# A change to a kernel

A Trainium2 kernel in raw Bass. Each change is traced through the code before it is run; then its result is given, and at the end why.

## The inputs

From the reference program:

~~~python
D_MODEL = 2048
BATCH = 1
SEQ = 128
DEPTH = 2
DEC_BATCH = 1
DEC_SEQ = 256
PAST_LEN = 128
GRID_W = 64
HEAD_DIM = 128
N_Q_HEADS = 12
N_KV_HEADS = 4
Q_PER_KV = N_Q_HEADS // N_KV_HEADS
ATTN_WIDTH = N_Q_HEADS * HEAD_DIM
KV_WIDTH = N_KV_HEADS * HEAD_DIM
WINDOW = 128
BLOCK = 128
ROPE_THETA = 10000.0
FOURIER_GROUPS = 4
FOURIER_WIDTH = D_MODEL // 4
FOURIER_GROUP_DIM = FOURIER_WIDTH // FOURIER_GROUPS
POOL_WINDOWS = (2, 4, 8, 16)
POOL_WIDTH = D_MODEL // 2
POOL_GROUP_DIM = POOL_WIDTH // len(POOL_WINDOWS)
SGU_HEADS = 4
SGU_WIDTH = D_MODEL // 2
SGU_GROUP_DIM = SGU_WIDTH // SGU_HEADS
SGU_CHUNK = 128
MIX_WIDTH = ATTN_WIDTH + FOURIER_WIDTH
IN_WIDTH = 2 * ATTN_WIDTH + 2 * KV_WIDTH + 2 * FOURIER_WIDTH
EVEN_SPLITS = (ATTN_WIDTH, ATTN_WIDTH + KV_WIDTH, ATTN_WIDTH + 2 * KV_WIDTH,
               2 * ATTN_WIDTH + 2 * KV_WIDTH, 2 * ATTN_WIDTH + 2 * KV_WIDTH + FOURIER_WIDTH)
N_ATTN_LAYERS = (DEPTH + 1) // 2
N_POOL_LAYERS = DEPTH // 2
EPS = 1e-6
def setup_inputs(seed: int = 0) -> dict:
    key = jax.random.key(seed)
    ks = jax.random.split(key, 18)
    f32 = jnp.float32
    nrm = lambda k, shp: jax.random.normal(k, shp, f32)
    d_inv = D_MODEL ** -0.5
    return {
        "x_prompt": nrm(ks[0], (BATCH, SEQ, D_MODEL)),
        "x_sample": nrm(ks[1], (DEC_BATCH, DEC_SEQ, D_MODEL)),
        "cache_k": nrm(ks[2], (DEC_BATCH, N_ATTN_LAYERS, PAST_LEN, N_KV_HEADS, HEAD_DIM)),
        "cache_v": nrm(ks[3], (DEC_BATCH, N_ATTN_LAYERS, PAST_LEN, N_KV_HEADS, HEAD_DIM)),
        "c": nrm(ks[4], (DEC_BATCH, D_MODEL)),
        "c_ctx": nrm(ks[5], (D_MODEL,)),
        "w_ada": nrm(ks[6], (DEPTH, D_MODEL, 3 * D_MODEL)) * (0.5 * d_inv),
        "b_ada": nrm(ks[7], (DEPTH, 3 * D_MODEL)) * 0.02,
        "norm_pre": 1.0 + 0.02 * nrm(ks[8], (DEPTH, D_MODEL)),
        "norm_post": 1.0 + 0.02 * nrm(ks[9], (DEPTH, D_MODEL)),
        "w_in": nrm(ks[10], (DEPTH, D_MODEL, IN_WIDTH)) * d_inv,
        "w_out": nrm(ks[11], (DEPTH, MIX_WIDTH, D_MODEL)) * (MIX_WIDTH ** -0.5),
        "attn_sink": 0.5 * nrm(ks[12], (N_ATTN_LAYERS, N_Q_HEADS)),
        "pool_w": nrm(ks[13], (N_POOL_LAYERS, len(POOL_WINDOWS), POOL_GROUP_DIM, POOL_GROUP_DIM)) * (POOL_GROUP_DIM ** -0.5),
        "pool_scale": 1.0 + 0.02 * nrm(ks[14], (N_POOL_LAYERS, POOL_WIDTH)),
        "sgu_norm": 1.0 + 0.02 * nrm(ks[15], (N_POOL_LAYERS, SGU_WIDTH)),
        "sgu_w": nrm(ks[16], (N_POOL_LAYERS, SGU_HEADS, SGU_CHUNK, SGU_CHUNK)) * (SGU_CHUNK ** -0.5),
        "sgu_b": 1.0 + 0.02 * nrm(ks[17], (N_POOL_LAYERS, SGU_HEADS, SGU_CHUNK)),
    }
def setup_inputs(seed=0):
    import zlib
    import numpy as np
    out = dict(_drawn_inputs(seed))
    spreads = {}
    factors = {'norm_pre': 2.951,
     'norm_post': 6.972,
     'attn_sink': 64.0,
     'pool_scale': 64.0,
     'sgu_norm': 58.352,
     'sgu_b': 61.271,
     'cache_k': 8.0,
     'cache_v': 8.0}
    for name, (base, spread) in spreads.items():
        noise = np.random.default_rng([zlib.crc32(name.encode()), seed]).standard_normal(out[name].shape)
        drawn = base * np.exp(spread * noise) if base else spread * noise
        out[name] = __import__('jax').numpy.asarray(drawn.astype(out[name].dtype))
    for name, factor in factors.items():
        out[name] = (out[name] * factor).astype(out[name].dtype)
    return out
~~~

## The kernel

This version passes the check below. Parts that the changes do not touch are left out, as marked.

~~~python
from contextlib import ExitStack
import concourse.bass as bass
from concourse import mybir
F32 = mybir.dt.float32
F32R = mybir.dt.float32r
BF16 = mybir.dt.bfloat16
ALU = mybir.AluOpType
ACT = mybir.ActivationFunctionType
AX = mybir.AxisListType
P = 128
D = 2048
TOKS = 3
NT = TOKS * P
KT = D // P
CW = 512
PIECES = 4
PIECE = D // PIECES
HEADS, KV_HEADS, HD = 12, 4, 128
Q_PER_KV = HEADS // KV_HEADS
ATT = HEADS * HD
EPS = 1e-6
SCALE = HD ** -0.5
WINDOWS = (2, 4, 8, 16)
GROUP = 256
HALF_F = P + 1
IN_CHUNKS = [
# ... lines 27 to 31 left out
N_IN = len(IN_CHUNKS[0])
N_OUT = D // CW
PER_LAYER = N_IN + N_OUT
CHUNKS = [(layer, kind, col) for layer in range(2)
          for kind, col in IN_CHUNKS[layer] + [("out", CW * j) for j in range(N_OUT)]]
NTH = [sum(x[:2] == CHUNKS[c][:2] for x in CHUNKS[:c]) for c in range(len(CHUNKS))]
ROPED = {"k": 0, "q": 1}
GATED = {"ga": 0, "gb": ATT, "gc": 0, "gd": 1024}
L1 = PER_LAYER
LAST = (L1 - 1, 2 * L1 - 1)
TILE_KS = 6
TILE_ORDER = (1, 2, 0)
PLACE = {t: n for n, t in enumerate(TILE_ORDER)}
FINAL = TILE_ORDER[-1]
DIAG_KS = 4
SPLIT_KS = 3
SHIFT_COL, SCALE_COL, GATE_COL = 0, 1, 2
BLOCKS = [(0, GATE_COL), (1, SCALE_COL), (1, SHIFT_COL), (1, GATE_COL)]
GATE_BLOCK = (0, 3)
SCALE_BLOCK, SHIFT_BLOCK = 1, 2
BIAS_ROW = {m: m for m in range(4)}
WEIGHT_ROW = {SCALE_BLOCK: 4, GATE_BLOCK[0]: 5, GATE_BLOCK[1]: 6}
GROUPS = 4
HALF_K = D // 2
WRING = 3
RAW = 4
FIRST_RAW = 3
EXTRA_AT = 6
def first_slot(n):
    return n % FIRST_RAW if n < EXTRA_AT else (FIRST_RAW + n - EXTRA_AT) % (FIRST_RAW + 1)
def first_turn(n):
    return sum(first_slot(i) == first_slot(n) for i in range(n + 1))
FIRST = 3
GATE_AT = [(FIRST, s) for s in (10, 12, 14)]
GATE_AT += [(FIRST + 1, s) for s in (2, 4, 8, 10, 12, 14)] + [(FIRST + 2, s) for s in (4, 8, 10, 12, 14)]
GATE_AT += [(c, s) for c in range(FIRST + 3, FIRST + 6) for s in range(4, KT, 2)]
SHIFT_AT = [(FIRST + 6, 3 + 17 * n // 10) for n in range(2 * KT)]
DOT_BLOCKS = [(GATE_BLOCK[0], GATE_AT), (SHIFT_BLOCK, SHIFT_AT)]
DOT_TILES = [(m, j) for m, _ in DOT_BLOCKS for j in range(KT)]
NTH_TILE = {x: n for n, x in enumerate(DOT_TILES)}
DOT_SLOTS = 2
LATE_LOADS = KT
KEPT, SPILLED = 0, (1, 2)
ROUNDS = KT // 2
STAGES = [[0], [1]] + [[2 * r, 2 * r + 1] for r in range(1, ROUNDS)]
STAGE_OF = {k: b for b, ks in enumerate(STAGES) for k in ks}
SLOTS = [2 * len(ks) for ks in STAGES]
PAIR = [len(ks) for ks in STAGES]
def round_order(r):
    return (2, 0, 1) if r % 2 == 0 else (1, 0, 2)
OPENING = [(2, 0), (0, 0), (2, 1), (0, 1), (1, 0), (1, 1)]
OPENING += [(c, 2 * r + i) for r in range(1, ROUNDS) for c in round_order(r) for i in range(2)]
HALVES = [(c, r) for r in range(ROUNDS) for c in round_order(r)]
HALVES += [(c, h) for c in range(FIRST, len(CHUNKS)) for h in range(KT // 2)]
NTH_HALF = {ch: n for n, ch in enumerate(HALVES)}
UNITS = [[(c, h)] for c, h in HALVES if c < FIRST]
UNITS += [[(c, h), (c, h + 1)] for c, h in HALVES if c >= FIRST and h % 2 == 0]
NTH_UNIT = {ch: n for n, unit in enumerate(UNITS) for ch in unit}
STAYS = []
for c_, k_ in OPENING:
    if c_ in SPILLED:
# ... lines 93 to 96 left out
NTH_STAY = {(c, k): n for n, (c, a, b) in enumerate(STAYS) for k in range(a, b + 1)}
def bank_set(c):
    return (c > 0) if c < FIRST else (c + 1) % 2
def head_units():
    return [(g, t, h) for g in range(HEADS // 4) for t in range(TOKS) for h in range(4)]
def timetable():
    at = {}
    def put(c, s, *entry):
        c, s = c + s // KT, s % KT
        at.setdefault(("at", c, s), []).append(entry)
    def pre(c, *entry):
        at.setdefault(("pre", c), []).append(entry)
    def first(n, *entry):
        put(*OPENING[n], *entry)
# ... lines 111 to 141 left out
    after = [NTH_HALF[L1, h] for h in range(2)]
# ... lines 143 to 178 left out
            put(L1, k - 1, "h_a", k + 1)
    put(L1, 0, "xn", 1, 1)
    for k in range(SPLIT_KS, KT):
        put(L1, k - 2 if k < 5 else k - 3, "h", 1, k)
        if k % 4 == 1 and k < 12:
            put(L1, k - 3, "xn", 1, k // 4 + 1)
    turns = []
    for c, (layer, kind, _) in enumerate(CHUNKS):
        nxt = c + 1
        if kind == "out":
            for n in range(2):
                put(c, 3 + n, "gate_y", c, n)
            if c not in LAST:
# ... lines 192 to 209 left out
            if kind in ROPED:
                put(nxt, (step * t + 2) // 2 * 2 + 1, "turn", c, t)
            if kind == "vd":
                put(nxt, step * t + 1, "evac2", c, t)
                put(nxt, step * t + 5, "mix", c, t)
    begin = 4
    for u in range(HEADS * TOKS):
        put(FIRST, begin + 2 * u + 2, "turn_p", u)
        put(FIRST, begin + 2 * u + 3, "pv", u)
    for c_, s_, c, t in turns:
        put(c_, s_, "turn", c, t)
    for u in range(HEADS * TOKS):
        put(FIRST, begin + 2 * u, "scores", u)
    for g in range(HEADS // 4):
        put(FIRST, begin + 2 * (12 * g + 11) + 4, "denominator", g)
    for k in range(8):
        put(8, k, "o", 0, k)
        put(L1 + 5 + k // 4, 6 + k % 4, "o", 1, k)
        for layer in range(2):
# ... lines 229 to 249 left out
    put(L1 + 9, 5, "mods", GATE_BLOCK[1])
    put(10, 5, "mods", SCALE_BLOCK)
    for layer, (c, s) in enumerate(((9, 6), (L1 + 9, 6))):
        put(c, s, "gate_turn", layer)
        put(c, s + 4, "gate_store", layer)
    return at
SIDE = {"first_ada", "first_cols", "h", "h_a", "h_b", "ada", "ada_cols", "gate_turn", "turn", "turn_p", "pv", "scores", "o", "dft_ctx", "dft_lat",
        "dft_ch", "pool", "pool_mix", "mix"}
def places():
    yield ("pre", 0)
    for c, s in OPENING:
        yield ("at", c, s)
    for c in range(FIRST, len(CHUNKS)):
        yield ("pre", c)
        for s in range(KT):
            yield ("at", c, s)
    yield ("pre", len(CHUNKS))
def hybrid_step(nc, x_prompt, x_sample, cond_cols, cond_flat, ada_first, first_cols, ada_tiles, ada_groups, ada_halves,
# ... lines 268 to 286 left out
    def opening_loads():
        yield from (("first_ada", 0, 0), ("first_ada", 0, 1), ("mm", 0), ("mm", 1))
        yield from (("first_ada", 1, 0), ("first_ada", 1, 1), ("mm", 2))
        yield from (("first_ada", 2, 0), ("first_ada", 2, 1), ("mm", 3), ("first_ada", 2, 2), ("first_ada", 2, 3))
        yield from (("mm", 4), ("mm", 5), ("first_ada", 3, 0))
        for b in range(3, len(STAGES)):
            for i in range(1, 4):
                yield ("mm", 3 * (b - 1) + i - 1)
                yield ("first_ada", b, i)
            if b + 1 < len(STAGES):
                yield ("first_ada", b + 1, 0)
# ... lines 298 to 317 left out
    with ExitStack() as ctx:
        place = [(nc.sbuf_base + 63) // 64 * 64]
        def tensor(name, shape, dt=F32, at=None):
            size = 4
            for n in shape:
                size *= n
            if at is None:
                at = place[0]
                place[0] += (size + 31) // 32 * 32
            return nc.alloc_sbuf_tensor_at(name, [P, *shape], dt, offset=at)
# ... lines 328 to 331 left out
        mixed = tensor("mixed", [TOKS, D])
        h_op = tensor("h_op", [2, KT, NT], F32R)
        region = place[0]
        qk_t = tensor("qk_t", [16, NT])
# ... lines 336 to 363 left out
        neg_max = tensor("neg_max", [36])
        row_sum = tensor("row_sum", [36])
# ... lines 366 to 374 left out
        def in_area(name, shape, at):
            return tensor(name, shape, at=area + 4 * at)
        v_nat = in_area("v_nat", [TOKS, CW], 0)
        cache_k_sb = in_area("cache_k_sb", [KV_HEADS, P], 1536)
        cache_v_sb = in_area("cache_v_sb", [CW], 2048)
        rope_sb = in_area("rope_sb", [2, 2, P], 2560)
        mask_sb = in_area("mask_sb", [2, P], 3072)
        probs = in_area("probs", [NT], 3328)
        probs_t = in_area("probs_t", [NT], 3712)
# ... lines 384 to 407 left out
        gate_rows = nc.dram_tensor("gate_rows", (2, 2, D), F32).ap()
        cond_rows = nc.dram_tensor("cond_rows", (2, D), F32).ap()
        dot_slots = [dot_raw, dot_raw2]
        bank = [ctx.enter_context(nc.psum_tensor(f"bank{i}", [P, CW], F32)) for i in range(8)]
        def acc(c, t):
            return bank[3 * bank_set(c) + t]
        def sem(name):
            return ctx.enter_context(nc.semaphore(name))
# ... lines 416 to 424 left out
        attn_in = sem("attn_in")
# ... lines 426 to 481 left out
        dve_own = sem("dve_own")
        def side_bank(e):
            return bank[6 + side_at[e][0]]
        def wait_full(eng, *e):
            eng.wait_ge(side_full[side_at[e][0]], side_at[e][1] + 1)
        def wait_free(eng, *e):
            eng.wait_ge(side_free[side_at[e][0]], side_at[e][1] + 1)
        def filled(ins, e):
            ins.then_inc(side_full[side_at[e][0]], 1)
        def freed(ins, e):
            ins.then_inc(side_free[side_at[e][0]], 1)
        def wait_acc(eng, c, t):
            if CHUNKS[c][1] in ROPED:
                eng.wait_ge(roped_ready, nth_roped[c, t] + 1)
            else:
                if c in LAST:
                    t = PLACE[t]
                before = sum(CHUNKS[b][1] not in ROPED and bank_set(b) == bank_set(c) for b in range(c))
                eng.wait_ge(acc_free[bank_set(c)], TOKS * before + t + 1)
        def wait_chunk(eng, c):
            eng.wait_ge(mm_done, NTH_HALF[c, KT // 2 - 1] + 1)
        def wait_tile(eng, c, t):
            if t != FINAL:
                eng.wait_ge(y_done, (TOKS - 1) * LAST.index(c) + PLACE[t] + 1)
            else:
                wait_chunk(eng, c)
        def wait_spilled(eng, n, t):
            eng.wait_ge(spilled, TOKS * n + t + 1)
        def wait_load(eng, *what):
            n = nth_load[what]
            eng.wait_ge(raw_in[n % RAW], 16 * (n // RAW + 1))
        def half_ahead(p):
            if p[0] == "at" and p[2] % 2 and not (p[1] in LAST and p[2] > KT - TILE_KS):
                half = NTH_HALF[p[1], p[2] // 2] + 2
                return half if half < len(HALVES) else None
        def half_source(half):
            u = NTH_UNIT[HALVES[half]]
            n = nth_load["mm", u]
            i = UNITS[u].index(HALVES[half])
            return raw[:, n % RAW, i * 2 * CW:(i + 1) * 2 * CW]
        def wait_h(eng, layer, k):
            eng.wait_ge(h_ready, layer * KT + k + 1)
        def nth_op(kind, layer, k):
            return 2 * KT * layer + (KT if kind == "o" else 0) + k
        units = head_units()
        gate_chunks = [(c, t) for c in range(len(CHUNKS)) if CHUNKS[c][1] in GATED for t in range(TOKS)]
        nth_gate = {ct: n for n, ct in enumerate(gate_chunks)}
        roped_chunks = [c for c in range(len(CHUNKS)) if CHUNKS[c][1] in ROPED]
# ... lines 530 to 533 left out
        first_q = roped_chunks[1]
        v_chunk = next(c for c in range(len(CHUNKS)) if CHUNKS[c][1] == "v")
# ... lines 536 to 538 left out
        def gate_of(layer, k):
            kinds = (("ga", "gb"), ("gc", "gd"))[layer]
            col = k * P
            for c, (at_layer, kind, _) in enumerate(CHUNKS):
                if at_layer == layer and kind in kinds and GATED[kind] + CW * NTH[c] == col // CW * CW:
                    return c
        block = ctx.enter_context(nc.Block())
        @block.sync
        def _(sp):
# ... lines 548 to 550 left out
            for what in loads:
                if what[0] == "first_ada":
# ... lines 553 to 556 left out
                    elif n >= FIRST_RAW:
# ... lines 558 to 560 left out
                        else:
                            wait_full(sp, "first_ada", old[1], 0)
                    b, i = what[1:]
                    sp.dma_start(first_place[first_slot(n)], ada_first[sum(SLOTS[:b]) + i])\
# ... lines 565 to 567 left out
                if n >= RAW:
# ... lines 569 to 575 left out
                    else:
                        wait_full(sp, "ada", old[1], old[2] // 2)
                slot = raw[:, n % RAW, :]
                if what[0] == "ada":
# ... lines 580 to 599 left out
        def _(pool):
            pool.memset(cond[:, :, :], 0.0).then_inc(cleared, 1)
            pool.memset(eps[:, :], EPS).then_inc(cleared, 1)
            def load_tiles(first, last):
                for n in range(first, last):
                    m, j = DOT_TILES[n]
                    slot = n % DOT_SLOTS
                    if n >= DOT_SLOTS:
                        pool.wait_ge(dotted, 2 * (n - DOT_SLOTS + 1))
                    pool.dma_start(dot_slots[slot][:, :], ada_tiles[n // KT, j]).then_inc(dot_in[slot], 16)
            def load_half(i):
                if i == 0:
                    pool.wait_ge(dotted, 2 * len(DOT_TILES))
                else:
                    pool.wait_ge(late_dotted, 4 * LATE_LOADS // 2)
                pool.dma_start(cond_half[:, :, :],
                               cond_rows[:, i * HALF_K:(i + 1) * HALF_K].partition_broadcast(P)).then_inc(half_in, 16)
            def load_pool_w(g):
                if g >= 2:
                    wait_full(pool, "pool_mix", g - 2, 1)
                pool.dma_start(pool_w_sb[:, g % 2, :, :],
                               pool_w[0, g].rearrange("(a p) n -> p a n", p=P))\
                    .then_inc(pool_w_in[g % 2], 16)
            pool.dma_start(ident[:, :], identity).then_inc(const_in, 16)
            pool.dma_start(first_c[:, :, :], first_cols).then_inc(first_in, 16)
            pool.dma_start(cond_fl[:, :], cond_flat).then_inc(cond_fl_in, 16)
            wait_h(pool, 0, 0)
            pool.dma_start(mod_c[:, :, :], mod_cols).then_inc(mod_in, 16)
            wait_full(pool, "first_ada", len(STAGES) - 1, 1)
            pool.dma_start(rope_sb[:, :, :, :], rope).then_inc(attn_in, 16)
            pool.dma_start(mask_sb[:, :, :], window_mask).then_inc(attn_in, 16)
            pool.dma_start(cache_k_sb[:, :, :], cache_kt).then_inc(attn_in, 16)
            pool.dma_start(cache_v_sb[:, :], cache_v).then_inc(attn_in, 16)
            pool.dma_start(sinks[:, :], sink_units.partition_broadcast(P)).then_inc(attn_in, 16)
            wait_spilled(pool, NTH_STAY[SPILLED[0], KT - 1], 0)
            pool.dma_start(new_k, partial[:, 0, 0, :]).then_inc(k_stored, 16)
            wait_acc(pool, v_chunk, 0)
            pool.dma_start(new_v, v_nat[:, 0, :]).then_inc(v_stored, 16)
            wait_h(pool, 0, KT - 1)
            load_tiles(0, DOT_SLOTS)
            pool.wait_ge(roped_ready, nth_roped[SPILLED[1], TOKS - 1] + 1)
            wait_full(pool, "turn", SPILLED[1], 0)
            pool.wait_ge(k_stored, 16)
            pool.wait_ge(cond_saved, 16)
            pool.dma_start(cond_sb[:, :, :], cond_rows.partition_broadcast(P)).then_inc(cond_rows_in, 16)
            load_tiles(DOT_SLOTS, KT + DOT_SLOTS)
            wait_full(pool, "pv", len(units) - 1)
            pool.dma_start(dft_sb[:, :], dft).then_inc(dft_in, 16)
            load_tiles(KT + DOT_SLOTS, 2 * KT)
            load_half(0)
            for t in range(TOKS):
                src = x_prompt[0] if t == 0 else x_sample[0, (t - 1) * P:t * P, :]
                pool.dma_start(x[:, t, :], src).then_inc(x_again, 16)
# ... lines 653 to 664 left out
        def _(pe):
            def operand(layer, kind, part, k, t):
                src = o_low if kind == "out" and k < 8 else h_op
                return src[:, part, k, t * P:(t + 1) * P]
# ... lines 669 to 725 left out
            def warm_products(c, count):
                pe.wait_ge(const_in, 16)
                if c > FIRST:
                    wait_acc(pe, c - 2, TOKS - 1)
                for _ in range(count):
                    pe.matmul(acc(c, TOKS - 1)[:, 0:P], ident[:, :], ident[:, :], start=True, stop=True)
            def side_product(e):
# ... lines 733 to 756 left out
                elif what == "first_cols":
                    b = e[1]
                    wait_free(pe, "first_ada", b, 1)
                    pe.wait_ge(const_in, 16)
                    for i in range(SLOTS[b]):
                        last = pe.transpose(out[:, i * P:(i + 1) * P], (rows, gate)[b % 2][:, i * P:(i + 1) * P],
                                            ident[:, :])
                elif what == "ada":
                    g, i = e[1:]
                    for q in (2 * i, 2 * i + 1):
                        n_ = nth_load["ada", g, q]
                        wait_load(pe, "ada", g, q)
                        for j in range(4):
                            last = pe.matmul(out[32 * j:32 * j + 32, :], cond[:, 4 * q + j, :],
# ... lines 771 to 774 left out
                elif what == "ada_cols":
                    wait_free(pe, "ada", e[1], 1)
                    for i in range(4):
                        last = pe.transpose(out[:, i * P:(i + 1) * P], ada_row[:, i * P:(i + 1) * P], ident[:, :])
# ... lines 779 to 797 left out
                    tiles = TILE_ORDER[:-1] if what == "h_a" else TILE_ORDER[-1:]
# ... lines 799 to 811 left out
                        pe.wait_ge(roped_ready, nth_roped[c, t] + 1)
                    else:
                        src = partial[:, c - 1, t, :]
                        wait_spilled(pe, NTH_STAY[c, KT - 1], t)
                    for h in range(4):
                        last = pe.transpose(out[:, h * P:(h + 1) * P], src[:, h * P:(h + 1) * P], ident[:, :])
                elif what == "scores":
                    g, t, i = units[e[1]]
                    h = 4 * g + i
                    kv = h // Q_PER_KV
                    wait_free(pe, "turn", first_q + g, t)
                    for s in range(1 if t == 0 else TOKS):
                        wait_free(pe, "turn", roped_chunks[0], s)
                    q = qk_t[:, h, t * P:(t + 1) * P]
                    if t == 0:
                        last = pe.matmul(out[:, 0:P], q, qk_t[:, HEADS + kv, 0:P], start=True, stop=True)
                    else:
                        pe.wait_ge(attn_in, 16 * 5)
                        pe.matmul(out[:, 0:2 * P], q, qk_t[:, HEADS + kv, P:NT], start=True, stop=True)
                        last = pe.matmul(out[:, 2 * P:NT], q, cache_k_sb[:, kv, :], start=True, stop=True)
                elif what == "turn_p":
                    u = e[1]
                    wait_free(pe, "scores", u)
                    for s in range(1 if units[u][1] == 0 else TOKS):
                        last = pe.transpose(out[:, s * P:(s + 1) * P], probs[:, s * P:(s + 1) * P], ident[:, :])
                elif what == "pv":
                    u = e[1]
                    g, t, i = units[u]
                    kv = (4 * g + i) // Q_PER_KV
                    wait_free(pe, "turn_p", u)
                    wait_acc(pe, v_chunk, TOKS - 1)
                    vs = slice(kv * HD, (kv + 1) * HD)
                    values = [v_nat[:, 0, vs]] if t == 0 else [v_nat[:, 1, vs], v_nat[:, 2, vs], cache_v_sb[:, vs]]
                    for s, v in enumerate(values):
                        last = pe.matmul(out[:, 0:HD], probs_t[:, s * P:(s + 1) * P], v,
                                         start=s == 0, stop=s == len(values) - 1)
                elif what == "dft_ctx":
                    ch = slice(e[1] * P, (e[1] + 1) * P)
                    wait_acc(pe, ub_chunk, 0)
                    pe.wait_ge(dft_in, 16)
                    last = pe.matmul(out[:, 0:256], v_nat[:, 0, ch], dft_128, start=True, stop=True)
                elif what == "dft_lat":
# ... lines 854 to 858 left out
                elif what == "dft_ch":
                    wait_free(pe, "dft_ctx", e[1])
                    wait_free(pe, "dft_lat", e[1])
                    trios = [(dft_c[:, 0:P], dft_c[:, P:2 * P], dft_chan[:, 1, :])]
                    trios += [(dft_l[:, a, 0, :], dft_l[:, a, 1, :], dft_chan[:, 1 + a, :]) for a in range(2)]
# ... lines 864 to 904 left out
        def _(act):
            own = [0]
            def then_own(ins):
                own[0] += 1
                ins.then_inc(act_own, 1)
                act.wait_ge(act_own, own[0])
            def round_half(half):
                c, h = HALVES[half]
                wait_load(act, "mm", NTH_UNIT[c, h])
                if half >= WRING:
                    act.wait_ge(mm_done, half - WRING + 1)
                src = half_source(half)
                act.activation(w_hi[:, half % WRING, :, :].rearrange("p k n -> p (k n)"), src, ACT.Copy)\
                    .then_inc(hi_ready, 1)
            def norm_x():
                for t in (0, 2):
                    act.wait_ge(x_in[t], 16)
                    act.activation(mixed[:, t, :], x[:, t, :], ACT.Square, accum_out=stat[:, 4, t:t + 1])\
                        .then_inc(x_squared, 1)
                    if t == 0:
                        act.wait_ge(x_squared, 1)
                        act.activation(junk[:, 0:1], stat[:, 4, 0:1], ACT.Sqrt)
                act.wait_ge(x_mean, 1)
                act.activation(stat[:, 6, :], stat[:, 5, :], ACT.Sqrt).then_inc(x_root, 1)
            def norm_piece(layer, j):
                if layer == 0:
                    act.wait_ge(x_scale, 1)
                else:
                    act.wait_ge(diag_ready, PLACE[TOKS - 1] + 1)
                cols = slice(j * PIECE, (j + 1) * PIECE)
                act.activation(mixed[:, TOKS - 1, cols], x[:, TOKS - 1, cols], ACT.Copy,
                               scale=stat[:, 7, TOKS - 1:TOKS]).then_inc(xn_act, 1)
            def square_y(c, t):
                n = TOKS * nth_out[c] + (PLACE[t] if c in LAST else t)
                j = CHUNKS[c][2] // CW
                if n:
                    act.wait_ge(y_squared, n)
                if c in LAST:
                    wait_tile(act, c, t)
                else:
                    wait_chunk(act, c)
                act.activation(y_junk, acc(c, t)[:, :], ACT.Square, accum_out=sq[:, t, j:j + 1])\
                    .then_inc(y_squared, 1)
            def part(e):
                what = e[0]
                if what == "cond_silu":
                    act.wait_ge(cond_fl_in, 16)
                    act.activation(cond_fl[:, :], cond_fl[:, :], ACT.Silu).then_inc(cond_fl_ready, 1)
                elif what == "cond_save":
                    act.wait_ge(cond_fl_ready, 1)
                    act.dma_start(cond_rows.rearrange("c (a n) -> (c a) n", n=32), cond_fl[:, :]).then_inc(cond_saved, 16)
                elif what == "h":
# ... lines 957 to 967 left out
                    wait_free(act, *e)
                    act.activation(h_op[:, 0, k, :], full, ACT.Copy).then_inc(op_hi, 1)
                elif what in ("h_a", "h_b"):
                    k = e[1]
# ... lines 972 to 985 left out
                    act.activation(h_op[:, 0, k, cols], full, ACT.Copy)\
                        .then_inc(part_hi if what == "h_a" else op_hi, 1)
                elif what == "o":
                    layer, k = e[1:]
                    wait_full(act, *e)
                    dst = (o_low if k < 8 else h_op)[:, 0, k, :]
                    act.activation(dst, side_bank(e)[:, 0:NT], ACT.Copy).then_inc(op_hi, 1)
                elif what == "turn":
                    c, t = e[1:]
                    wait_full(act, *e)
                    h0 = HEADS if CHUNKS[c][1] == "k" else 4 * NTH[c]
                    freed(act.activation(qk_t[:, h0:h0 + 4, t * P:(t + 1) * P],
                                         side_bank(e)[:, :].rearrange("p (h n) -> p h n", h=4), ACT.Copy), e)
                elif what == "turn_p":
                    n = P if units[e[1]][1] == 0 else NT
                    wait_full(act, *e)
                    freed(act.activation(probs_t[:, 0:n], side_bank(e)[:, 0:n], ACT.Copy), e)
                elif what == "scores":
                    u = e[1]
                    n = P if units[u][1] == 0 else NT
                    act.wait_ge(neg_max_ready, u + 1)
                    freed(act.activation(probs[:, 0:n], side_bank(e)[:, 0:n], ACT.Exp, bias=neg_max[:, u:u + 1],
                                         scale=SCALE, accum_out=row_sum[:, u:u + 1]), e)
                elif what == "denominator":
                    g = e[1]
                    act.wait_ge(sink_shifted, g + 1)
                    act.activation(sink_exp[:, 12 * g:12 * g + 12], inv_sum[:, 12 * g:12 * g + 12], ACT.Exp)\
                        .then_inc(sink_exped, 1)
                elif what == "evac":
# ... lines 1015 to 1026 left out
                        act.activation(silu[:, n % 2, :], src, ACT.Silu).then_inc(silu_ready, 1)
                    elif kind == "out":
                        square_y(c, t)
                    elif kind in ("v", "ub", "uc"):
                        wait_chunk(act, c)
                        if kind == "ub" and t == 0:
                            wait_full(act, "pv", len(units) - 1)
                            act.wait_ge(v_stored, 16)
                        dst = u_pool[:, t, NTH[c] * CW:(NTH[c] + 1) * CW] if kind == "uc" else v_nat[:, t, :]
                        act.activation(dst, src, ACT.Copy).then_inc(acc_free[bank_set(c)], 1)
                    elif kind == "vd":
                        n = TOKS * NTH[c] + t
                        act.wait_ge(ln_var_ready, n + 1)
# ... lines 1040 to 1064 left out
                elif what == "gate_store":
                    wait_free(act, "gate_turn", e[1])
                    act.dma_start(gate_rows[e[1]].rearrange("c (j n) -> (c j) n", n=P), junk[0:32, 0:P])\
                        .then_inc(gate_stored, 16)
# ... lines 1069 to 1086 left out
                elif what == "y_root":
# ... lines 1088 to 1091 left out
                    act.activation(stat[:, 2, t:t + 1], sq[:, t, j:j + 1], ACT.Sqrt, scale=1.0 / D,
                                   bias=stat[:, 1, t:t + 1]).then_inc(y_root, 1)
                elif what == "x_square":
                    t = e[1]
                    for i, cols in enumerate((slice(0, D),) if t != FINAL else (slice(0, D // 2), slice(D // 2, D))):
                        act.wait_ge(x_ready, PIECES * PLACE[t] + cols.stop // PIECE)
                        act.activation(mixed[:, t, cols], x[:, t, cols], ACT.Square,
                                       accum_out=stat[:, 4 + 4 * i, t:t + 1]).then_inc(x_squared, 1)
                elif what == "x_root":
                    t = e[1]
# ... lines 1102 to 1104 left out
                    else:
                        act.wait_ge(x_squared, 2 + TOKS + 1)
                        act.wait_ge(x_mean, 2)
                        ss, rest = stat[:, 8, t:t + 1], stat[:, 5, t:t + 1]
                    act.activation(stat[:, 6, t:t + 1], ss, ACT.Sqrt, scale=1.0 / D, bias=rest).then_inc(x_root, 1)
                elif what == "round":
                    round_half(e[1])
# ... lines 1112 to 1128 left out
        def _(dve):
            own = [0]
            def then_own(ins):
                own[0] += 1
                ins.then_inc(dve_own, 1)
                dve.wait_ge(dve_own, own[0])
            def split_half(half):
                dve.wait_ge(hi_ready, half + 1)
                src = half_source(half)
                hi = w_hi[:, half % WRING, :, :].rearrange("p k n -> p (k n)").bitcast(F32)
                dve.tensor_tensor(w_lo[:, half % WRING, :, :].rearrange("p k n -> p (k n)"), src, hi, ALU.subtract)\
                    .then_inc(lo_ready, 1)
            def weigh_row(product, tile, cond_row, total):
                return dve.scalar_tensor_tensor(out=product, in0=tile, scalar=1.0, in1=cond_row,
                                                op0=ALU.mult, op1=ALU.mult, accum_out=total)
            def norm_x():
                dve.wait_ge(x_squared, 2)
                dve.tensor_scalar(stat[:, 5, :], stat[:, 4, :], 1.0 / D, EPS, ALU.mult, ALU.add).then_inc(x_mean, 1)
                dve.wait_ge(x_root, 1)
                dve.reciprocal(stat[:, 7, :], stat[:, 6, :]).then_inc(x_scale, 1)
                dve.wait_ge(x_scale, 1)
            def norm_piece(j):
                cols = slice(j * PIECE, (j + 1) * PIECE)
                for t in range(TOKS - 1):
                    dve.tensor_scalar(mixed[:, t, cols], x[:, t, cols], stat[:, 7, t:t + 1], None, ALU.mult)\
                        .then_inc(xn_ready, 1)
            def y_mix(c, t):
                n_cond = min(t, 1)
                dve.wait_ge(gate_in[n_cond], 16 * (nth_out[c] + 1))
                dve.wait_ge(y_squared, TOKS * nth_out[c] + PLACE[t] + 1)
                col = CHUNKS[c][2]
                dve.tensor_tensor(mixed[:, t, col:col + CW], acc(c, t)[:, :], silu[:, n_cond, :], ALU.mult)\
                    .then_inc(acc_free[bank_set(c)], 1)
            def residual(layer, t):
                wait_acc(dve, LAST[layer], t)
                dve.wait_ge(y_root, TOKS * layer + PLACE[t] + 1)
                then_own(dve.reciprocal(stat[:, 3, t:t + 1], stat[:, 2, t:t + 1]))
                if layer == 0:
                    dve.wait_ge(x_again, 16 * TOKS)
                for j in range(PIECES):
                    cols = slice(j * PIECE, (j + 1) * PIECE)
                    dve.scalar_tensor_tensor(out=x[:, t, cols], in0=mixed[:, t, cols], scalar=stat[:, 3, t:t + 1],
                                             in1=x[:, t, cols], op0=ALU.mult, op1=ALU.add).then_inc(x_ready, 1)
# ... lines 1172 to 1198 left out
            def part(e):
# ... lines 1200 to 1205 left out
                elif what == "spill":
# ... lines 1207 to 1213 left out
                    else:
                        wait_spilled(dve, NTH_STAY[c, begin - 1], t)
                        dve.tensor_tensor(part_, acc(c, t)[:, :], part_, ALU.add).then_inc(spilled, 1)
                elif what == "first_ada":
# ... lines 1218 to 1223 left out
                    if b >= 2:
                        wait_full(dve, "first_cols", b - 2)
                    freed(dve.tensor_copy(dst[:, 0:n_], side_bank(e)[:, 0:n_]), e)
                elif what == "first_cols":
# ... lines 1228 to 1230 left out
                    def both(row):
                        return first_c[:, row, ks].unsqueeze(2).to_broadcast([P, n_, 2])
# ... lines 1233 to 1246 left out
                elif what == "ada":
                    g, i = e[1:]
                    wait_full(dve, *e)
                    if i == 0:
                        if g:
                            wait_full(dve, "ada_cols", g - 1)
                        freed(dve.tensor_copy(ada_row[:, :], side_bank(e)[:, :]), e)
                    else:
                        wait_free(dve, "ada", g, 0)
                        freed(dve.tensor_tensor(ada_row[:, :], side_bank(e)[:, :], ada_row[:, :], ALU.add), e)
                elif what == "ada_cols":
# ... lines 1258 to 1262 left out
                elif what == "dot":
# ... lines 1264 to 1275 left out
                    else:
                        two = "p (a n) -> p a n"
                        ins = weigh_row(gate_junk, tile.rearrange(two, a=2), cond_row.rearrange(two, a=2),
                                      mods[:, m, c_, j:j + 1])
                    ins.then_inc(dotted, 1)
                elif what == "late_dot":
                    i, a, c_ = e[1:]
# ... lines 1283 to 1294 left out
                elif what == "mods":
                    m = e[1]
                    sums = mods[:, m, :, :]
                    def both(row):
                        return mod_c[:, row, :].unsqueeze(1).to_broadcast([P, 2, KT])
# ... lines 1300 to 1303 left out
                    elif m == SCALE_BLOCK:
                        wait_free(dve, "ada_cols", GROUPS - 1)
                    else:
                        dve.wait_ge(dotted, 2 * (NTH_TILE[m, KT - 1] + 1))
# ... lines 1308 to 1321 left out
                elif what in ("h_a", "h_b"):
# ... lines 1323 to 1329 left out
                    dve.tensor_tensor(h_op[:, 1, k, cols], h_full[k % 2][:, cols], h_op[:, 0, k, cols].bitcast(F32),
                                      ALU.subtract).then_inc(part_ready if what == "h_a" else h_ready, 1)
                elif what == "o":
                    layer, k = e[1:]
                    dst = o_low if k < 8 else h_op
                    dve.wait_ge(op_hi, nth_op("o", layer, k) + 1)
                    freed(dve.tensor_tensor(dst[:, 1, k, :], side_bank(e)[:, 0:NT], dst[:, 0, k, :].bitcast(F32),
                                            ALU.subtract), e)
                elif what == "scores":
                    u = e[1]
                    t = units[u][1]
                    n = P if t == 0 else NT
                    s = side_bank(e)
                    wait_full(dve, *e)
                    if u == 0:
                        dve.wait_ge(attn_in, 16 * 5)
                        then_own(dve.tensor_scalar(neg_sinks[:, :], sinks[:, :], -1.0, None, ALU.mult))
                    if t:
                        other = slice((2 - t) * P, (3 - t) * P)
                        then_own(dve.tensor_tensor(s[:, other], s[:, other], mask_sb[:, t - 1, :], ALU.add))
                    then_own(dve.tensor_reduce(row_max[:, u:u + 1], s[:, 0:n], AX.X, ALU.max))
                    dve.tensor_scalar(neg_max[:, u:u + 1], row_max[:, u:u + 1], -SCALE, neg_sinks[:, u:u + 1],
                                      ALU.mult, ALU.min).then_inc(neg_max_ready, 1)
                elif what == "pv":
                    g, t, i = units[e[1]]
                    h = 4 * g + i
                    wait_full(dve, *e)
                    freed(dve.tensor_copy(mixed[:, t, h * HD:(h + 1) * HD], side_bank(e)[:, 0:HD]), e)
                elif what == "denominator":
                    g = e[1]
                    s = slice(12 * g, 12 * g + 12)
                    dve.wait_ge(neg_max_ready, 12 * (g + 1))
                    dve.tensor_tensor(inv_sum[:, s], sinks[:, s], neg_max[:, s], ALU.add).then_inc(sink_shifted, 1)
                    dve.wait_ge(sink_exped, g + 1)
                    then_own(dve.tensor_tensor(sink_exp[:, s], sink_exp[:, s], row_sum[:, s], ALU.add))
                    dve.reciprocal(inv_sum[:, s], sink_exp[:, s]).then_inc(inv_ready, 1)
                elif what == "evac":
# ... lines 1367 to 1375 left out
                    elif kind in GATED:
                        n = nth_gate[c, t]
                        dve.wait_ge(silu_ready, n + 1)
                        g_sb = silu[:, n % 2, :]
                        col = GATED[kind] + CW * NTH[c]
                        if kind == "ga":
                            g = NTH[c]
                            dve.wait_ge(inv_ready, g + 1)
                            if t == 0:
                                wait_free(dve, "pv", 12 * g + 11)
                            for i in range(4):
                                u = 12 * g + 4 * t + i
                                o = mixed[:, t, col + i * HD:col + (i + 1) * HD]
                                last = dve.scalar_tensor_tensor(out=o, in0=o, scalar=inv_sum[:, u:u + 1],
                                                                in1=g_sb[:, i * HD:(i + 1) * HD],
                                                                op0=ALU.mult, op1=ALU.mult)
# ... lines 1392 to 1517 left out
    def cos_sin(n):
        a = 2 * np.pi * (np.outer(np.arange(n), np.arange(n)) % n) / n
        return np.cos(a) / np.sqrt(n), np.sin(a) / np.sqrt(n)
# ... lines 1521 to 1525 left out
    def pool(length, window):
        at = np.arange(length)
        lo, hi = np.clip(at - window // 2, 0, length), np.clip(at + window // 2, 0, length)
        src = np.arange(length)[:, None]
        return ((src >= lo) & (src < hi)) / (hi - lo) - (src == at)
# ... lines 1531 to 1537 left out
def kernel(x_prompt, x_sample, cache_k, cache_v, c, c_ctx, w_ada, b_ada, norm_pre, norm_post, w_in, w_out,
# ... lines 1539 to 1542 left out
    def block(m):
        layer, third = BLOCKS[m]
        return a["w_ada"][layer, :, D * third:D * (third + 1)]
    def columns(row):
        return row.reshape(KT, P).T
    def tiles(m):
        return block(m).T.reshape(KT, P, D)
    def groups(m):
        w = block(m).reshape(GROUPS, KT // GROUPS, P, GROUPS, CW)
        return w.transpose(3, 0, 2, 1, 4).reshape(GROUPS, GROUPS, P, D)
    def halves(m):
        w = block(m).T.reshape(KT // 2, 2, P, 2, HALF_K)
        return w.transpose(3, 0, 2, 1, 4).reshape(2, KT // 2, P, D)
    def packed_chunks(w):
        layers, _, cols = w.shape
        return w.reshape(layers, KT, P, cols // CW, CW).transpose(0, 3, 2, 1, 4).reshape(layers, cols // CW, P, KT * CW)
    def packed_stage(b):
        ks, width = KT // SLOTS[b], P * len(STAGES[b])
        thirds = a["w_ada"][0].reshape(SLOTS[b], ks, P, 3, D)[:, :, :, [SCALE_COL, SHIFT_COL]]
        cols = thirds[..., STAGES[b][0] * P:STAGES[b][0] * P + width]
        return cols.transpose(0, 2, 1, 3, 4).reshape(SLOTS[b], P, D)
# ... lines 1564 to 1591 left out
    for name, v in arrays.items():
        v = np.ascontiguousarray(v)
        feed[f"in_{name}"] = v
        aps[name] = nc.dram_tensor(f"in_{name}", v.shape, mybir.dt.from_np(v.dtype), kind="ExternalInput").ap()
    for name, shape in outs.items():
        aps[name] = nc.dram_tensor(f"out_{name}", shape, F32, kind="ExternalOutput").ap()
# ... lines 1598 to 1603 left out
~~~

## The check

Each version is built for the chip and then run in the instruction-level simulator with its race detector on. The run must end, and the outputs must be finite and agree with the reference within bounds. A version can fail by a data race, a semaphore race, a deadlock, NaN or inf, wrong values, a read of memory that it has not written, or a refusal by the build. The simulator fills memory that was never written with NaN and refuses most reads of bytes that still belong to an earlier tile.

## Change 1, to the kernel above

~~~diff
--- before.py
+++ after.py
@@ -71,6 +71,7 @@
 NTH_TILE = {x: n for n, x in enumerate(DOT_TILES)}
 DOT_SLOTS = 2
 LATE_LOADS = KT
+VALUES_LAG = 2
 KEPT, SPILLED = 0, (1, 2)
 ROUNDS = KT // 2
 STAGES = [[0], [1]] + [[2 * r, 2 * r + 1] for r in range(1, ROUNDS)]
@@ -182,7 +183,6 @@
         put(L1, k - 2 if k < 5 else k - 3, "h", 1, k)
         if k % 4 == 1 and k < 12:
             put(L1, k - 3, "xn", 1, k // 4 + 1)
-    turns = []
     for c, (layer, kind, _) in enumerate(CHUNKS):
         nxt = c + 1
         if kind == "out":
@@ -213,13 +213,12 @@
                 put(nxt, step * t + 1, "evac2", c, t)
                 put(nxt, step * t + 5, "mix", c, t)
     begin = 4
-    for u in range(HEADS * TOKS):
-        put(FIRST, begin + 2 * u + 2, "turn_p", u)
-        put(FIRST, begin + 2 * u + 3, "pv", u)
-    for c_, s_, c, t in turns:
-        put(c_, s_, "turn", c, t)
-    for u in range(HEADS * TOKS):
-        put(FIRST, begin + 2 * u, "scores", u)
+    for n in range(HEADS * TOKS + VALUES_LAG):
+        put(FIRST, begin + 2 * n, "attend", n)
+        if 0 < n <= HEADS * TOKS:
+            put(FIRST, begin + 2 * n, "turn_p", n - 1)
+        if n < HEADS * TOKS:
+            put(FIRST, begin + 2 * n, "exp", n)
     for g in range(HEADS // 4):
         put(FIRST, begin + 2 * (12 * g + 11) + 4, "denominator", g)
     for k in range(8):
@@ -253,7 +252,7 @@
         put(c, s, "gate_turn", layer)
         put(c, s + 4, "gate_store", layer)
     return at
-SIDE = {"first_ada", "first_cols", "h", "h_a", "h_b", "ada", "ada_cols", "gate_turn", "turn", "turn_p", "pv", "scores", "o", "dft_ctx", "dft_lat",
+SIDE = {"first_ada", "first_cols", "h", "h_a", "h_b", "ada", "ada_cols", "gate_turn", "turn", "turn_p", "attend", "o", "dft_ctx", "dft_lat",
         "dft_ch", "pool", "pool_mix", "mix"}
 def places():
     yield ("pre", 0)
@@ -643,7 +642,7 @@
             pool.wait_ge(cond_saved, 16)
             pool.dma_start(cond_sb[:, :, :], cond_rows.partition_broadcast(P)).then_inc(cond_rows_in, 16)
             load_tiles(DOT_SLOTS, KT + DOT_SLOTS)
-            wait_full(pool, "pv", len(units) - 1)
+            wait_full(pool, "attend", len(units) + VALUES_LAG - 1)
             pool.dma_start(dft_sb[:, :], dft).then_inc(dft_in, 16)
             load_tiles(KT + DOT_SLOTS, 2 * KT)
             load_half(0)
@@ -815,36 +814,38 @@
                         wait_spilled(pe, NTH_STAY[c, KT - 1], t)
                     for h in range(4):
                         last = pe.transpose(out[:, h * P:(h + 1) * P], src[:, h * P:(h + 1) * P], ident[:, :])
-                elif what == "scores":
-                    g, t, i = units[e[1]]
-                    h = 4 * g + i
-                    kv = h // Q_PER_KV
-                    wait_free(pe, "turn", first_q + g, t)
-                    for s in range(1 if t == 0 else TOKS):
-                        wait_free(pe, "turn", roped_chunks[0], s)
-                    q = qk_t[:, h, t * P:(t + 1) * P]
-                    if t == 0:
-                        last = pe.matmul(out[:, 0:P], q, qk_t[:, HEADS + kv, 0:P], start=True, stop=True)
-                    else:
-                        pe.wait_ge(attn_in, 16 * 5)
-                        pe.matmul(out[:, 0:2 * P], q, qk_t[:, HEADS + kv, P:NT], start=True, stop=True)
-                        last = pe.matmul(out[:, 2 * P:NT], q, cache_k_sb[:, kv, :], start=True, stop=True)
+                elif what == "attend":
+                    if e[1] >= VALUES_LAG:
+                        u = e[1] - VALUES_LAG
+                        g, t, i = units[u]
+                        kv = (4 * g + i) // Q_PER_KV
+                        wait_free(pe, "turn_p", u)
+                        wait_acc(pe, v_chunk, TOKS - 1)
+                        vs = slice(kv * HD, (kv + 1) * HD)
+                        values = [v_nat[:, 0, vs]] if t == 0 else [v_nat[:, 1, vs], v_nat[:, 2, vs], cache_v_sb[:, vs]]
+                        for s, v in enumerate(values):
+                            last = pe.matmul(out[:, NT:NT + HD], probs_t[:, s * P:(s + 1) * P], v,
+                                             start=s == 0, stop=s == len(values) - 1)
+                    if e[1] < len(units):
+                        u = e[1]
+                        g, t, i = units[u]
+                        h = 4 * g + i
+                        kv = h // Q_PER_KV
+                        wait_free(pe, "turn", first_q + g, t)
+                        for s in range(1 if t == 0 else TOKS):
+                            wait_free(pe, "turn", roped_chunks[0], s)
+                        q = qk_t[:, h, t * P:(t + 1) * P]
+                        if t == 0:
+                            last = pe.matmul(out[:, 0:P], q, qk_t[:, HEADS + kv, 0:P], start=True, stop=True)
+                        else:
+                            pe.wait_ge(attn_in, 16 * 5)
+                            pe.matmul(out[:, 0:2 * P], q, qk_t[:, HEADS + kv, P:NT], start=True, stop=True)
+                            last = pe.matmul(out[:, 2 * P:NT], q, cache_k_sb[:, kv, :], start=True, stop=True)
                 elif what == "turn_p":
                     u = e[1]
-                    wait_free(pe, "scores", u)
+                    wait_free(pe, "attend", u)
                     for s in range(1 if units[u][1] == 0 else TOKS):
                         last = pe.transpose(out[:, s * P:(s + 1) * P], probs[:, s * P:(s + 1) * P], ident[:, :])
-                elif what == "pv":
-                    u = e[1]
-                    g, t, i = units[u]
-                    kv = (4 * g + i) // Q_PER_KV
-                    wait_free(pe, "turn_p", u)
-                    wait_acc(pe, v_chunk, TOKS - 1)
-                    vs = slice(kv * HD, (kv + 1) * HD)
-                    values = [v_nat[:, 0, vs]] if t == 0 else [v_nat[:, 1, vs], v_nat[:, 2, vs], cache_v_sb[:, vs]]
-                    for s, v in enumerate(values):
-                        last = pe.matmul(out[:, 0:HD], probs_t[:, s * P:(s + 1) * P], v,
-                                         start=s == 0, stop=s == len(values) - 1)
                 elif what == "dft_ctx":
                     ch = slice(e[1] * P, (e[1] + 1) * P)
                     wait_acc(pe, ub_chunk, 0)
@@ -1000,12 +1001,21 @@
                     n = P if units[e[1]][1] == 0 else NT
                     wait_full(act, *e)
                     freed(act.activation(probs_t[:, 0:n], side_bank(e)[:, 0:n], ACT.Copy), e)
-                elif what == "scores":
+                elif what == "attend":
+                    if e[1] >= VALUES_LAG:
+                        g, t, i = units[e[1] - VALUES_LAG]
+                        h = 4 * g + i
+                        wait_full(act, *e)
+                        ins = act.activation(mixed[:, t, h * HD:(h + 1) * HD], side_bank(e)[:, NT:NT + HD], ACT.Copy)
+                        if e[1] >= len(units):
+                            freed(ins, e)
+                elif what == "exp":
                     u = e[1]
                     n = P if units[u][1] == 0 else NT
                     act.wait_ge(neg_max_ready, u + 1)
-                    freed(act.activation(probs[:, 0:n], side_bank(e)[:, 0:n], ACT.Exp, bias=neg_max[:, u:u + 1],
-                                         scale=SCALE, accum_out=row_sum[:, u:u + 1]), e)
+                    freed(act.activation(probs[:, 0:n], side_bank(("attend", u))[:, 0:n], ACT.Exp,
+                                         bias=neg_max[:, u:u + 1], scale=SCALE, accum_out=row_sum[:, u:u + 1]),
+                          ("attend", u))
                 elif what == "denominator":
                     g = e[1]
                     act.wait_ge(sink_shifted, g + 1)
@@ -1030,7 +1040,7 @@
                     elif kind in ("v", "ub", "uc"):
                         wait_chunk(act, c)
                         if kind == "ub" and t == 0:
-                            wait_full(act, "pv", len(units) - 1)
+                            wait_full(act, "attend", len(units) + VALUES_LAG - 1)
                             act.wait_ge(v_stored, 16)
                         dst = u_pool[:, t, NTH[c] * CW:(NTH[c] + 1) * CW] if kind == "uc" else v_nat[:, t, :]
                         act.activation(dst, src, ACT.Copy).then_inc(acc_free[bank_set(c)], 1)
@@ -1335,7 +1345,9 @@
                     dve.wait_ge(op_hi, nth_op("o", layer, k) + 1)
                     freed(dve.tensor_tensor(dst[:, 1, k, :], side_bank(e)[:, 0:NT], dst[:, 0, k, :].bitcast(F32),
                                             ALU.subtract), e)
-                elif what == "scores":
+                elif what == "attend":
+                    if e[1] >= len(units):
+                        return
                     u = e[1]
                     t = units[u][1]
                     n = P if t == 0 else NT
@@ -1350,11 +1362,6 @@
                     then_own(dve.tensor_reduce(row_max[:, u:u + 1], s[:, 0:n], AX.X, ALU.max))
                     dve.tensor_scalar(neg_max[:, u:u + 1], row_max[:, u:u + 1], -SCALE, neg_sinks[:, u:u + 1],
                                       ALU.mult, ALU.min).then_inc(neg_max_ready, 1)
-                elif what == "pv":
-                    g, t, i = units[e[1]]
-                    h = 4 * g + i
-                    wait_full(dve, *e)
-                    freed(dve.tensor_copy(mixed[:, t, h * HD:(h + 1) * HD], side_bank(e)[:, 0:HD]), e)
                 elif what == "denominator":
                     g = e[1]
                     s = slice(12 * g, 12 * g + 12)
@@ -1382,7 +1389,7 @@
                             g = NTH[c]
                             dve.wait_ge(inv_ready, g + 1)
                             if t == 0:
-                                wait_free(dve, "pv", 12 * g + 11)
+                                wait_free(dve, "attend", 12 * g + 11 + VALUES_LAG)
                             for i in range(4):
                                 u = 12 * g + 4 * t + i
                                 o = mixed[:, t, col + i * HD:col + (i + 1) * HD]
~~~

### Trace

1. Hunks in order.
   - `VALUES_LAG = 2` is new.
   - `turns = []` and its loop go. Lines 192 to 209 are left out, so any other use of that name is not visible.
   - The timetable replaces `scores`, `turn_p`, `pv` by `attend` n = 0..37, `turn_p` n-1 for n = 1..36 and `exp` n = 0..35, all at `begin + 2 * n`.
   - `SIDE` gains `attend` and loses `scores` and `pv`. `exp` is not in it.
   - The pool wait for `dft_sb` moves to `attend` 37.
   - PE `attend` puts values of unit n-2 in columns 384:512 and scores of unit n in 0:384 of one side bank. `turn_p` waits on `attend`.
   - ACT `attend` copies the values to `mixed`, and ACT `exp` does the exponential and frees the bank.
   - The `ub` evacuation wait moves to `attend` 37.
   - DVE `attend` takes the old score work and returns for n >= 36. The DVE `pv` copy goes.
   - The `ga` gate waits for `attend` 12g+13 free.

2. Shapes. `NT` = 384 and `HD` = 128, so `out[:, NT:NT + HD]` ends at column 512 of a `[P, 512]` fp32 bank, exactly 2 KiB. Both halves fit. ACT reads PSUM and writes SBUF, which is legal.

3. Do the accumulation flags damage the values? For n = 4 the values group of unit 2 (t = 0) has one matmul with start and stop. For n = 7 the group of unit 5 has three matmuls, completed before the first score matmul. The score matmul's start clears bits over the whole bank but not data (the Trainium skill, PSUM page). Nothing adds into 384:512 afterwards, so the values survive.

4. First trips. n = 0: PE writes scores 0, DVE raises `neg_max_ready` to 1, ACT `exp` 0 writes `probs` and frees the bank. n = 1: PE writes scores 1, then `turn_p` 0 after `wait_free(pe, "attend", 0)`. ACT copies `probs_t`, then runs `exp` 1. n = 2: PE waits for `turn_p` 0 free, computes values 0, then scores 2. The needed ACT copy stands in place 1, before `exp` 1. No cycle appears.

5. Could `probs` or `probs_t` be overwritten early? ACT in place n runs `attend` n, `turn_p` n-1, `exp` n. `wait_full` on `turn_p` n-1 shows that PE has read `probs` of unit n-1 before `exp` n writes it. PE issued values n-2 before that transpose, and matmuls complete in program order, so `probs_t` of n-2 is no longer read when ACT writes n-1. Closed.

6. Last trips. n = 36: PE does values 34 and then `turn_p` 35. ACT frees `attend` 36 through `if e[1] >= len(units)` and DVE returns. n = 37: PE waits for `turn_p` 35 free and writes values 35; ACT copies and frees. Every `attend` has one free: 36 from `exp`, 2 from the copy. For n < 36 the freeing `exp` follows the copy on ACT's strict FIFO queue.

7. Could the gate wait lock DVE? For g = 0, `wait_free(dve, "attend", 13)` needs `exp` 13, which needs DVE's own `attend` 13. That stands at offset 4+26 = 30. `denominator` 0 stands at 4+22+4 = 30 and is put after the attend loop. The gate already waits for `inv_ready` from that denominator, so a live gate stands after it. g = 1 gives 54 and 54, g = 2 gives 78 and 78. Closed. Unit 12g+11 is copied by ACT before `exp` 12g+13, or by the freeing copy at 37, so `mixed` is complete.

8. Does the new writer of `mixed` collide with the old tenants? ACT's copy waits for `attend` full, which follows all earlier PE transposes of the normalised input. Gate g touches columns of group g only, after the wait of step 7. `dft_sb` and the `ub` write of `v_nat` wait for `attend` 37 full, the last PE read of the values and the cache. Closed on the printed lines. The exact `ub` place is left out; the wait moves by one step only, from offset 77 to 78.

9. Who touches the bank of `attend` n once it is full? ACT: `wait_full(act, *e)`, then a read of `side_bank(e)[:, NT:NT + HD]`. DVE: `wait_full(dve, *e)`, then `tensor_reduce(... s[:, 0:n] ...)`, and for t > 0 first `tensor_tensor(s[:, other], s[:, other], ...)`, which also writes. Both waits name the same semaphore and the same value. Does anything put one after the other? ACT's copy increments nothing for n < 36, and DVE waits for nothing from it. ACT waits for `neg_max_ready` only in `exp`, after the copy. So nothing orders the two.

10. Concretely, at n = 2 ACT reads columns 384:512 while DVE reads 0:128 of the same bank, all partitions. At n = 4 (t = 1) DVE reads and writes columns 128:256 while ACT reads 384:512; the bytes are disjoint. The Trainium skill's PSUM page says that two engines in one bank and quadrant collide even at disjoint columns, reads against reads included, and asks for ordering by bank rather than by address.

11. Did the old code have such an overlap here? Old `scores`: DVE worked, then ACT after `neg_max_ready`. Old `pv`: DVE alone. `y_mix` waits for `y_squared` before it reads the bank ACT has squared, and `o` waits for `op_hi`. Each printed bank with two readers has a chain; the merged `attend` bank has none. PE does not join the conflict, since the next use of that bank waits for its free.

12. Weighing. Deadlock, stale probabilities, accumulation flags and reused areas all close. What remains is the unordered ACT and DVE pair on one PSUM bank, first at n = 2 and with a DVE write from n = 4. Both engines leave the same wait, so overlap is the natural schedule. The forecast is a bank conflict; the doubt is whether the detector judges by bank or by bytes, because by bytes the pair is disjoint.

Verdict before the run: it fails with a data race (chance of passing: 30 in 100).

### Result

The version failed with a data race.

~~~text
PsumBankConflict: PSUM bank conflict (core 0): Activation READ(bank7) and the earlier DVE READ(bank7) both use PSUM bank 7, partitions 0-31, and nothing orders them: the earlier instruction is DVE instruction #152 and engine Activation is only synchronized with DVE instructions through #150.
Prior Instruction I-8428 : DVE TensorReduce wait:S[side_full1]>=16 out=[dt.float32@row_max_82_set+2:[[36, 128], [1, 1]]] in=[dt.float32@bank7_set:[[512, 128], [1, 128]]] op=AluOpType.max axis=AxisListType.X  update:S[dve_own]++1
Current Instruction I-6795 : ACT Activation wait:S[side_full1]>=16 out=[dt.float32@mixed_53_set:[[6144, 128], [1, 128]]] in=[dt.float32@bank7_set+384:[[512, 128], [1, 128]], 0, 1, 0] func=ActivationFunctionType.Copy 
~~~

## Trying a fix

Steps 9 and 10 found it: DVE #152 is unit 2's `tensor_reduce` (`row_max` plus 2), and the Activation copies unit 0's values from bank7 plus 384, both behind `side_full1` at 16. The copy must also wait for that unit's `neg_max_ready`.

~~~diff
--- before.py
+++ after.py
@@ -1007,4 +1007,6 @@
                         h = 4 * g + i
                         wait_full(act, *e)
+                        if e[1] < len(units):
+                            act.wait_ge(neg_max_ready, e[1] + 1)
                         ins = act.activation(mixed[:, t, h * HD:(h + 1) * HD], side_bank(e)[:, NT:NT + HD], ACT.Copy)
                         if e[1] >= len(units):
~~~

`neg_max_ready` reaches n + 1 only after DVE's mask add and reduce of unit n, so both bank accesses precede the copy. Places 36 and 37 have no DVE work and skip the wait. The `exp` of the same place already needs this count, and DVE needs nothing from the `turn_p` between, so no cycle appears. A second fault in the left-out lines, hidden behind the conflict, is the remaining doubt. Chance of passing: 87 in 100.

The patched version passed the check.

The pass confirms that waiting for `neg_max_ready` orders the pair; the patched version was not run on a chip. It cures the fault. The copy can no longer overlap DVE's mask and reduce, which is the overlap that had to go; it also waits for the `tensor_scalar` after them, which does not touch the bank, and ACT's in-order `turn_p` copy is held too. DVE could instead wait for the copy through a new semaphore. "Places 36 and 37 have no DVE work" is false: `"denominator"` 2 stands at offset 78; only DVE "attend" returns.

## Why change 1 failed

Two engines on one PSUM bank and quadrant must be ordered, even read against read on different columns; the detector enforces this and the PSUM page of the Trainium skill states it. Before the change the values had a bank visit of their own, which DVE alone read, and the scores passed from DVE to ACT through `neg_max_ready`.

A run on a chip could go wrong: the page reports PSUM_COLLISION and wrong data from colliding reads at disjoint columns.

The trace in hindsight. The forecast before the first run was right. Steps 9 and 10 decided it and hold: the message shows the pair at n = 2 that step 10 names. In step 11 the words that the merged bank has no chain are right for the copy only: `exp` still waited for `neg_max_ready`. The result settles the doubt of step 12: the detector judges by bank, not by bytes. Step 8 rests partly on left-out lines for the `ub` place; the patched version keeps those waits and showed no fault there.

To carry over. When two products are merged into one PSUM bank on the same quadrants, list every access to the bank after the shared full signal and find an order by semaphores between each two accesses from different engines, even where both only read and their columns are disjoint. A semaphore between the two engines that covers only one of the accesses is not enough.
